# A change to a kernel

A Trainium2 kernel in raw Bass. Each change is traced through the code before it is run; then its result is given, and at the end why.

## The inputs

From the reference program:

~~~python
D_MODEL = 2048
BATCH = 1
SEQ = 256
DEPTH = 1
CHUNK = 64
EPS = 1e-5
SSD_EXPAND = 2
SSD_D_INNER = SSD_EXPAND * D_MODEL
SSD_HEAD_DIM = 64
SSD_HEADS = SSD_D_INNER // SSD_HEAD_DIM
SSD_GROUPS = 8
SSD_HEADS_PER_GROUP = SSD_HEADS // SSD_GROUPS
SSD_STATE = 128
SSD_CONV = 4
SSD_CONV_DIM = SSD_D_INNER + 2 * SSD_GROUPS * SSD_STATE
MLA_HEADS = 16
MLA_Q_RANK = 512
MLA_KV_RANK = 512
MLA_NOPE = 128
MLA_ROPE = 64
MLA_V = 128
MLA_QK = MLA_NOPE + MLA_ROPE
ROPE_THETA = 10000.0
Q_BLOCK = 128
N_BRANCH = 2
PEER_HEADS = 8
PEER_N_KEYS = 128
PEER_EXPERTS = PEER_N_KEYS * PEER_N_KEYS
PEER_TOPK = 16
PEER_D_KEY = 256
PEER_HALF = PEER_D_KEY // 2
PEER_TOKEN_BLOCK = 128
DEEPNORM_ALPHA = (2 * DEPTH) ** 0.25
DEEPNORM_BETA = (8 * DEPTH) ** -0.25
IN_WIDTHS = (SSD_D_INNER, SSD_CONV_DIM, SSD_HEADS, MLA_Q_RANK, MLA_KV_RANK, MLA_ROPE, N_BRANCH * D_MODEL)
IN_DIM = sum(IN_WIDTHS)
IN_OFFSETS = tuple(int(v) for v in np.cumsum(IN_WIDTHS)[:-1])
~~~

The reference program's inputs, by name, type and shape:

~~~text
x: float32 [1, 256, 2048]
c: float32 [1, 2048]
positions: int32 [1, 256]
w_ada: float32 [1, 2048, 12288]
b_ada: float32 [1, 12288]
w_in: float32 [1, 2048, 15488]
b_gate: float32 [1, 4096]
conv_w: float32 [1, 4, 6144]
conv_b: float32 [1, 6144]
dt_bias: float32 [1, 64]
A_log: float32 [1, 64]
D_skip: float32 [1, 64]
ssd_norm_w: float32 [1, 4096]
w_ssd_out: float32 [1, 4096, 2048]
q_norm_w: float32 [1, 512]
w_uq: float32 [1, 512, 3072]
kv_norm_w: float32 [1, 512]
w_ukv: float32 [1, 512, 4096]
w_mla_out: float32 [1, 2048, 2048]
w_mix_out: float32 [1, 2048, 2048]
ln1_g: float32 [1, 2048]
ln1_b: float32 [1, 2048]
peer_w_q: float32 [1, 2048, 2048]
peer_keys_1: float32 [1, 128, 128]
peer_keys_2: float32 [1, 128, 128]
peer_u: float32 [1, 16384, 2048]
peer_v: float32 [1, 16384, 2048]
ln2_g: float32 [1, 2048]
ln2_b: float32 [1, 2048]
~~~

## The kernel

This version passes the check below. Parts that the changes do not touch are left out, as marked.

~~~python
import math
from contextlib import ExitStack
import numpy as np
import concourse.bass as bass
from concourse import mybir
F32 = mybir.dt.float32
F32R = mybir.dt.float32r
U32 = mybir.dt.uint32
I32 = mybir.dt.int32
ALU = mybir.AluOpType
ACT = mybir.ActivationFunctionType
AX_X = mybir.AxisListType.X
ds = bass.ds
P = 128
D = 2048
SEQ = 256
BLK = SEQ // P
DC = D // P
EPS = 1e-5
SSD_IN = 2 * D
HEADS = 64
HD = 64
GROUPS = 8
HG = HEADS // GROUPS
CONV_DIM = SSD_IN + 2 * GROUPS * P
CT = CONV_DIM // P
MLA_HEADS = 16
RANK = 512
RC = RANK // P
NOPE, ROPE, MV = 128, 64, 128
PEER_HEADS, KEYS, TOPK = 8, 128, 16
ALPHA = 2 ** 0.25
SCALE = (NOPE + ROPE) ** -0.5
W = 512
SBUF_START = 16384 - 32
QH, KVH = NOPE + ROPE, NOPE + MV
COL_Z = 0
COL_X = SSD_IN
COL_B = COL_X + SSD_IN
COL_C = COL_B + GROUPS * P
COL_DT = SSD_IN + CONV_DIM
COL_QA = COL_DT + HEADS
# ... lines 43 to 48 stand in the diff
COLS_T1, COLS_T2 = 120, 248
PC_CW = (0, 48, COLS_T1, COLS_T1 + 48)
PC_C, PC_QN, PC_KVN = 96, 112, 116
PC_NW, PC_CB, PC_BG, PC_ADA = COLS_T1 + 96, COLS_T2, COLS_T2 + 48, COLS_T2 + 80
COLS_ALL = 360
U_LOW = 0
U_ATT, N_ATT = 10, 8
U_MLA, N_MLA = 42, 8
U_SSD, N_SSD = 58, 20
U_G0, N_G0 = 138, 8
U_SO, N_SO = 154, 16
U_MIX, N_MIX = 186, 8
# ... lines 61 to 66 stand in the diff
    c[:, C_ID:C_ID + P] = np.eye(P)
    c[:, C_UP:C_UP + P] = r[:, None] <= r[None, :]
    c[:, C_ST:C_ST + P] = r[:, None] > r[None, :]
    c[:, C_ONE:C_ONE + P] = 1.0
    c[0, C_MK + 192:C_MK + 256] = -1e30
    c[0, C_MQ:C_MQ + 64] = 1.0
    c[:, C_IOTA:C_IOTA + TOPK] = np.arange(TOPK)
    c[:, C_FREQ:C_FREQ + 32] = (10000.0 ** (-np.arange(0, ROPE, 2) / ROPE)).astype(np.float32)
    c[:, C_EPS] = EPS
    return c
class Steps:
    def __init__(self, eng, sem):
        self.eng, self.sem, self.n, self.trips = eng, sem, 0, 0
    def step(self, ins):
        self.n += 1
        ins.then_inc(self.sem, 1)
    def wait(self, but=0):
        self.eng.wait_ge(self.sem, self.trips + self.n - but)
    def link(self, ins):
        self.step(ins)
        self.wait()
    def enter(self, i, per, first=0):
        self.trips, self.per, self.at = i * per - first * per, per, self.n
# ... lines 90 to 92 left out
def build(nc, a, out, stop="all"):
    ctx = ExitStack()
    with ctx:
        KB = 1024
        def at(name, offset, shape, dt=F32):
            return nc.alloc_sbuf_tensor_at(name, shape, dt, offset=SBUF_START + int(offset))
        small = [160]
        def sm(name, shape, dt=F32):
# ... lines 101 to 104 left out
        def sem(name):
            return ctx.enter_context(nc.semaphore(name))
        con = sm("con", [P, C_ALL])
        cols = sm("cols", [P, COLS_ALL])
        csil = sm("csil", [P, DC])
        adacol = sm("adacol", [P, 2 * DC])
        dtb = sm("dtb", [P, HEADS])
        anegA = sm("anegA", [P, HEADS])
        dskip = sm("dskip", [P, HEADS])
# ... lines 114 to 117 left out
        cos2 = sm("cos2", [P, BLK, ROPE])
        sin2 = sm("sin2", [P, BLK, ROPE])
        keysT = sm("keysT", [P, 2, KEYS])
        st = sm("st", [P, 64])
        acc = sm("acc", [P, 2, W])
# ... lines 123 to 129 left out
        h_hi = at("h_hi", 78 * KB, [P, DC, SEQ], F32R)
        h_lo = at("h_lo", 94 * KB, [P, DC, SEQ], F32R)
# ... lines 132 to 136 left out
        xnT = at("xnT", 142 * KB, [P, DC, SEQ])
        oT = at("oT", 126 * KB, [P, DC, SEQ])
        cqT_hi = at("cqT_hi", 142 * KB, [P, RC, SEQ], F32R)
        cqT_lo = at("cqT_lo", 146 * KB, [P, RC, SEQ], F32R)
        ckT_hi = at("ckT_hi", 150 * KB, [P, RC, SEQ], F32R)
        ckT_lo = at("ckT_lo", 154 * KB, [P, RC, SEQ], F32R)
        yT = at("yT", 126 * KB, [P, 2 * DC, SEQ])
        yT_lo = at("yT_lo", 126 * KB, [P, 2 * DC, SEQ], F32R)
        mx_hi = at("mx_hi", 126 * KB, [P, DC, SEQ], F32R)
        mx_lo = at("mx_lo", 142 * KB, [P, DC, SEQ], F32R)
# ... lines 147 to 152 stand in the diff
        krows = at("krows", 160 * KB, [P, 2, KEYS])
        posi = at("posi", 161 * KB, [P, BLK], I32)
        posf = at("posf", 161 * KB + 32, [P, BLK])
        ang = at("ang", 161 * KB + 64, [P, BLK, 32])
        turn = at("turn", 161 * KB + 512, [P, BLK, 32])
        angs = at("angs", 162 * KB, [P, 2, BLK, 32])
        cn = at("cn", 158 * KB, [P, BLK, RANK])
        junk = at("junk", 162 * KB, [P, RANK])
        sp = [at(f"sp{j}", 166 * KB + 512 * j, [P, BLK, HEADS]) for j in range(6)]
        krt = at("krt", 170 * KB, [P, BLK, ROPE])
        krs = at("krs", 170 * KB + 512, [P, BLK, ROPE])
# ... lines 164 to 223 left out
        ps = ctx.enter_context(nc.psum_tensor("ps", [P, 2, 2, W], F32))
        aux = ctx.enter_context(nc.psum_tensor("aux", [P, 4, W], F32))
        auxf = aux[:, :, :].rearrange("p b n -> p (b n)")
        psf = ps[:, :, :, :].rearrange("p a b n -> p (a b n)")
        raw_full = [sem(f"raw_full{j}") for j in range(4)]
        hi_ready = sem("hi_ready")
        lo_ready = sem("lo_ready")
        pe_used = sem("pe_used")
        params_in = sem("params_in")
# ... lines 233 to 238 stand in the diff
        ada2_used = sem("ada2_used")
        ada3_full = [sem(f"ada3_full{j}") for j in range(2)]
# ... lines 241 to 248 left out
        c_ready = sem("c_ready")
        x_normed = sem("x_normed")
        x_turned = sem("x_turned")
        xT_ready = sem("xT_ready")
        angles_ready = sem("angles_ready")
        sines_ready = sem("sines_ready")
        h_full = sem("h_full")
        h_hi_ready = sem("h_hi_ready")
        h_ready = sem("h_ready")
        sumsq_ready = sem("sumsq_ready")
# ... lines 259 to 261 left out
        cn_split = sem("cn_split")
# ... lines 263 to 341 left out
        held = sem("held")
        dve_step = sem("dve_step")
# ... lines 344 to 355 stand in the diff
        def on(phase):
            return order.index(phase) <= upto
        last_unit = {"setup": U_LOW, "low": U_ATT, "att": U_MLA, "mla": U_SSD, "ssd": U_G0, "g0": U_SO,
                     "so": U_MIX, "mix": U_WQ, "h2": U_WQ, "wq": U_END, "all": U_END}[stop]
# ... lines 360 to 363 left out
        def _(sp_):
            def load(base, j, i, per, src):
                n = base + j
                sp_.wait_ge(lo_ready, i * per + (n + 1))
                sp_.sem_inc(held, 1)
                kcs, width = src.shape[1:]
                dst = raw[:, n % 4, :, 0:width] if kcs == 4 else \
                    raw[:, n % 4].rearrange("p a b -> p (a b)")[:, 0:kcs * width].rearrange(
                        "p (kc n) -> p kc n", kc=kcs)
# ... lines 373 to 461 stand in the diff
                    sp_.dma_start(out[0, b * P:(b + 1) * P, :], fin[:, :]).then_inc(out_done, 16)
                sp_.wait_ge(out_done, 16 * BLK)
        @block.tensor
        def _(pe):
            mm = nc.tensor.matmul
            def wait_unit(base, j, i, per):
                pe.wait_ge(lo_ready, i * per + (base + j + 5))
            def token_unit(base, j, i, per, x_hi, x_lo, k0, klast, outs, width=W, kcs=4, used=True):
                wait_unit(base, j, i, per)
                n = (base + j) % 2
                hi, lo = whi[:, n], wlo[:, n]
                if kcs != 4:
                    hi, lo = (w.rearrange("p a b -> p (a b)")[:, 0:kcs * width].rearrange(
                        "p (kc n) -> p kc n", kc=kcs) for w in (hi, lo))
                for kc in range(kcs):
                    k = k0 + kc
                    for b in range(BLK):
                        t = slice(b * P, b * P + P)
                        mm(outs[b], x_hi[:, k, t], hi[:, kc, 0:width], start=(k == 0), stop=False)
                        mm(outs[b], x_lo[:, k, t], hi[:, kc, 0:width], start=False, stop=False)
                        last = mm(outs[b], x_hi[:, k, t], lo[:, kc, 0:width], start=False, stop=(k == klast))
                if used:
                    last.then_inc(pe_used, 1)
            def channel_unit(base, j, i, per, x_hi, x_lo, k0, klast, tiles, kcs=4, used=True, width=P):
                wait_unit(base, j, i, per)
                n = (base + j) % 2
                hi, lo = whi[:, n], wlo[:, n]
                if kcs != 4:
                    hi, lo = (w.rearrange("p a b -> p (a b)")[:, 0:kcs * width].rearrange(
# ... lines 491 to 502 left out
            pe.sem_inc(pe_used, 2)
            pe.sem_inc(diff_done, 2)
            pe.sem_inc(acc_summed, 2)
            pe.wait_ge(params_in, 16 * 18)
            for j, (first, n) in enumerate(((0, COLS_T1), (COLS_T1, P), (COLS_T2, COLS_ALL - COLS_T2))):
                last = nc.tensor.transpose(aux[:, 0, first:first + n], rows[0:n, j, :], ident[0:n, 0:n])
            last.then_inc(rows_turned, 1)
# ... lines 510 to 515 stand in the diff
                if r >= 2:
                    pe.wait_ge(xT_ready, r - 1)
# ... lines 518 to 534 stand in the diff
                    pe.wait_ge(cn_ready, s + 1)
                    for t in range(RC):
                        for b in range(BLK):
                            last = nc.tensor.transpose(
# ... lines 539 to 557 stand in the diff
                        last = nc.tensor.transpose(aux[:, b, 64 * k:64 * k + 64], dk[:, k, b * P:b * P + P],
                                                   ident[0:64, 0:64])
# ... lines 560 to 565 left out
            if on("att"):
                pe.wait_ge(cn_split, 2)
# ... lines 568 to 762 left out
        def _(act):
            F = nc.scalar.activation
            S = Steps(act, act_step)
            def hi(base, j, i, per, cols_=W):
                n = base + j
                act.wait_ge(raw_full[n % 4], full_count(base, j, i, per))
                act.wait_ge(pe_used, i * per + (n + 1))
                F(whi[:, n % 2, :, 0:cols_], raw[:, n % 4, :, 0:cols_], ACT.Copy).then_inc(hi_ready, 1)
            def hi_flat(base, j, i, per, count):
                n = base + j
                act.wait_ge(raw_full[n % 4], full_count(base, j, i, per))
                act.wait_ge(pe_used, i * per + (n + 1))
                F(whi[:, n % 2].rearrange("p a b -> p (a b)")[:, 0:count],
                  raw[:, n % 4].rearrange("p a b -> p (a b)")[:, 0:count], ACT.Copy).then_inc(hi_ready, 1)
            def slab_done(base, j, i, per):
                act.wait_ge(pe_used, i * per + (base + j + 3))
            def root(dst, src, scale):
                F(dst, src, ACT.Sqrt, bias=con[:, C_EPS:C_EPS + 1], scale=scale).then_inc(std_ready, 1)
# ... lines 781 to 786 stand in the diff
            F(anegA[:, :], anegA[:, :], ACT.Exp).then_inc(neg_a, 1)
            for b in range(BLK):
                norm_root(b + 1)
# ... lines 790 to 806 stand in the diff
                        if s or b:
                            act.wait_ge(sumsq_ready, 2 * s + b)
                        F(junk[:, :], ps[:, s, b, :], ACT.Square, accum_out=st[:, 32 + 2 * s + b:33 + 2 * s + b])\
# ... lines 810 to 812 left out
                def split_cn(s, norm_col, dst):
                    act.wait_ge(cn_turned, s + 1)
# ... lines 815 to 831 stand in the diff
                    hi(U_ATT, k, 0, 0)
                    if k == 0:
                        split_cn(1, PC_KVN, ckT_hi)
# ... lines 835 to 837 left out
                F(kpeT[:, :], aux[:, 3, 0:SEQ], ACT.Copy).then_inc(kpe_read, 1)
            act.sem_inc(row_stored, 16)
            def ada2_bias(slab):
                act.wait_ge(row_stored, slab * 16 + 16)
                nc.scalar.dma_start(adarow[:, :], a["b_ada"][:, ds(slab * W + ADA1 * W, W)]).then_inc(bias_in, 16)
            def ada2_store(slab):
                act.wait_ge(row_ready, slab + 2)
                nc.scalar.dma_start(ada_rows[:, ds(slab * W, W)], adarow[:, :]).then_inc(row_stored, 16)
            if on("att"):
                with act.Fori(0, 4) as i:
# ... lines 848 to 852 left out
                    F(qr[:, :, :, :].rearrange("p b h n -> p (b h n)"), ps[:, 0, 0, :], ACT.Copy).then_inc(qr_copied, 1)
# ... lines 854 to 857 left out
                    F(vt[:, 0, :], aux[:, 0, :], ACT.Copy).then_inc(att_evac_a, 1)
# ... lines 859 to 1035 left out
        def _(dve):
# ... lines 1037 to 1039 left out
            def lo(base, j, i, per, cols_=W):
                n = base + j
                dve.wait_ge(hi_ready, i * per + (n + 1))
                V.tensor_tensor(wlo[:, n % 2, :, 0:cols_], raw[:, n % 4, :, 0:cols_],
                                whi[:, n % 2, :, 0:cols_].bitcast(F32), ALU.subtract).then_inc(lo_ready, 1)
            def lo_flat(base, j, i, per, count):
# ... lines 1046 to 1048 left out
                V.tensor_tensor(flat(wlo[:, n % 2]), flat(raw[:, n % 4]), flat(whi[:, n % 2]).bitcast(F32),
                                ALU.subtract).then_inc(lo_ready, 1)
            def slab_done(base, j, i, per):
                dve.wait_ge(pe_used, i * per + (base + j + 3))
# ... lines 1053 to 1061 left out
            def normalise(dst, src, number):
                stats(src)
                moments()
# ... lines 1065 to 1071 stand in the diff
            dve.sem_inc(row_used, ROWS)
            dve.wait_ge(rows_turned, 1)
# ... lines 1074 to 1080 stand in the diff
                    if k == 0:
                        last = V.tensor_scalar(acc_, tile[:, kc, :], csil[:, k:k + 1], None, ALU.mult)
                    else:
                        last = V.scalar_tensor_tensor(acc_, tile[:, kc, :], csil[:, k:k + 1], acc_, ALU.mult, ALU.add)
# ... lines 1085 to 1104 stand in the diff
            S.wait()
            c1 = 6.28125
            c2 = float(np.float32(np.round((2 * math.pi - c1) * 2 ** 21) / 2 ** 21))
            c3 = float(np.float32(2 * math.pi - c1 - c2))
            for k in range(2):
                link(V.tensor_scalar(turn[:, :, :], ang[:, :, :], 1 / (2 * math.pi), 0.25 * k, ALU.mult, ALU.add))
                link(V.tensor_scalar(turn[:, :, :], turn[:, :, :], 12582912.0, None, ALU.add))
                link(V.tensor_scalar(turn[:, :, :], turn[:, :, :], 12582912.0, None, ALU.subtract))
                src = ang
                for c in (c1, c2, c3):
                    link(V.scalar_tensor_tensor(angs[:, k], turn[:, :, :], -c, src[:, :, :] if src is ang else src,
                                                ALU.mult, ALU.add))
                    src = angs[:, k]
# ... lines 1118 to 1147 stand in the diff
                        dve.wait_ge(ada3_full[e], (slab - ADA_SSD) * 64 + 16 * (q + 1))
                    else:
                        dve.wait_ge(ada2_full[j % 4], slab * 32 + 16 * (j // 4 + 1))
# ... lines 1151 to 1161 stand in the diff
                    rsqrt(st[:, 36 + 2 * s:38 + 2 * s], s + 3)
                    if s:
                        dve.wait_ge(cn_turned, s)
                    for b in range(BLK):
                        last = V.tensor_scalar(cn[:, b, :], ps[:, s, b, :], st[:, 36 + 2 * s + b:37 + 2 * s + b],
                                               None, ALU.mult)
                        S.step(last) if b == 0 else last.then_inc(cn_ready, 1)
                def split_cn(s, norm_col, dst_hi, dst_lo):
                    for t in range(RC):
                        dve.wait_ge(cn_hi_ready, RC * s + (t | 1) + 1)
                        last = V.scalar_tensor_tensor(
                            dst_lo[:, t, :], auxf[:, 1024 * s + t * SEQ:1024 * s + (t + 1) * SEQ],
# ... lines 1174 to 1190 stand in the diff
                dve.wait_ge(dk_turned, 2)
                bc = dtb[:, :].unsqueeze(1).broadcast_to([P, BLK, HEADS])
                link(V.tensor_tensor(sp[0][:, :, :], aux[:, 0:2, 0:HEADS], bc, ALU.add))
                link(V.tensor_scalar(sp[1][:, :, :], sp[0][:, :, :], -1.0, None, ALU.mult))
                V.tensor_tensor(sp[2][:, :, :], sp[0][:, :, :], sp[1][:, :, :], ALU.min).then_inc(sp_x, 1)
                dve.wait_ge(sines_ready, 4)
                S.step(V.tensor_tensor(krt[:, :, :], aux[:, 0:2, 64:128], cos2[:, :, :], ALU.mult))
                V.tensor_tensor(krs[:, :, :], aux[:, 0:2, 64:128], sin2[:, :, :], ALU.mult).then_inc(b_free, 1)
                dve.wait_ge(b_free, 1)
                S.wait()
                for e in range(2):
                    S.step(V.tensor_tensor(kpe2[:, :, e, 0:32], krt[:, :, 0:32], krs[:, :, 32:64], ALU.subtract))
                    last = V.tensor_tensor(kpe2[:, :, e, 32:64], krs[:, :, 0:32], krt[:, :, 32:64], ALU.add)
                    S.step(last) if e == 0 else last.then_inc(kpe_ready, 1)
# ... lines 1205 to 1268 left out
            if on("mla"):
# ... lines 1270 to 1274 left out
                with dve.Fori(0, 2) as i:
                    S.enter(i, 4 + 2 * (DC - 1))
                    for s in range(2):
                        slab = i * 2 + (ADA_MLA + s)
# ... lines 1279 to 1288 left out
            if on("ssd"):
                SSD_STEPS = 25 + DC - 1
                def ssd_pair(i, first):
                    for g in range(2):
                        u = 10 * g
                        grp = i * 2 + g
                        slab = grp + ADA_SSD
# ... lines 1296 to 1495 left out
            if on("all"):
                dve.wait_ge(ln2_in, 32)
                dve.wait_ge(qT_a, 4)
                for b in range(BLK):
# ... lines 1500 to 1539 left out
                    V.tensor_tensor(fin[:, :], fin[:, :], ln2[:, 1, :], ALU.add).then_inc(fin_ready, 1)
        @block.gpsimd
        def _(pool):
            G = nc.gpsimd
            S = Steps(pool, pool_step)
            def ada2(slab, q, in_ssd=False):
                for e in range(2):
                    j = 2 * q + e
                    if in_ssd:
                        pool.wait_ge(ada3_used, (slab - ADA_SSD) * 8 + (j + 1))
# ... lines 1550 to 1559 stand in the diff
            if on("ssd"):
                pool.wait_ge(ada2_used, 4 + 8 * ADA_SSD)
                pool.wait_ge(decay_ready, 1)
                pool.wait_ge(params_in, 16 * 18)
                pool.wait_ge(pe_used, U_SSD + 2)
# ... lines 1565 to 1594 left out
            if on("mix"):
# ... lines 1596 to 1603 left out
                for k, n in enumerate(("ln1_g", "ln1_b")):
                    G.dma_start(ln1[:, k, :], a[n].broadcast_to([P, D])).then_inc(res_in, 16)
            if on("h2"):
                pool.wait_ge(ada_in_ready, 16 * 4)
                G.tensor_scalar(scale2, scale2, 1.0, None, ALU.add).then_inc(scale_plus, 1)
            if on("all"):
                pool.wait_ge(h2_ready, BLK)
                for k, n in enumerate(("ln2_g", "ln2_b")):
                    G.dma_start(ln2[:, k, :], a[n].broadcast_to([P, D])).then_inc(ln2_in, 16)
                for b in range(BLK):
                    base = b * PEER_HEADS * 2 * TOPK
                    def pair(i):
                        for k in range(2):
                            pool.wait_ge(expert_ready, i * 2 + (PEER_HEADS * b + k + 1))
                            for s, table in enumerate(("peer_u", "peer_v")):
                                for e in range(TOPK):
                                    r = base + (2 * k + s) * TOPK + e
                                    if b == 0 and r in (0, 1):
                                        pool.wait_ge(lo_ready, U_END + 3 + r)
# ... lines 1623 to 1625 left out
                                    pool.sem_inc(held, 1)
                                    G.indirect_dma_start(
                                        out=rrow[:, r % ROWS, :], out_offset=None, in_=a[table][0],
                                        in_offset=bass.IndirectOffsetOnAxis(ap=eid[:, k, e:e + 1], axis=0))\
                                        .then_inc(row_full[r % ROWS], 16)
# ... lines 1631 to 1646 stand in the diff
    build(nc, aps, out)
    result = run_bass_kernel_spmd(nc, [arrays], core_ids=[0])
    return result.results[0]["out"]
~~~

## The check

Each version is built for the chip and then run in the instruction-level simulator with its race detector on. The run must end, and the outputs must be finite and agree with the reference within bounds. A version can fail by a data race, a semaphore race, a deadlock, NaN or inf, wrong values, a read of memory that it has not written, or a refusal by the build. The simulator fills memory that was never written with NaN and refuses most reads of bytes that still belong to an earlier tile. The race detector takes semaphore waits and drains, with what follows from them, as order. Queue order serves between TensorE's matmuls and transposes, except in the row-tile case below; on another engine it does not order a compute instruction's write after an earlier compute instruction's read, whatever the distance. It also counts as data races, when nothing orders them, two engines on one PSUM bank and 32-partition quadrant, reads included; two matmuls from different row tiles of one tiling mode into one bank and quadrant; and two Pool instructions in which different Q7 cores both read or both write the same 16 partitions, the cores being counted from each operand's start partition. A wait on an engine's compute instruction covers its earlier compute instructions. Most reads of SBUF or PSUM bytes last written under another tensor's name are refused, padding included.

## Change 1, to the kernel above

~~~diff
--- before.py
+++ after.py
@@ -43,6 +43,8 @@
 COL_KVA = COL_QA + RANK
 COL_KR = COL_KVA + RANK
 COL_G = COL_KR + ROPE
+COL_END = COL_G + 2 * D
+S_Z, S_X, S_LOW, S_G = 0, 8, 16, 18
 C_ID, C_UP, C_ST, C_ONE, C_MK, C_MQ, C_IOTA, C_FREQ = 0, 128, 256, 384, 512, 768, 896, 912
 C_EPS = 944
 C_ALL = 945
@@ -61,6 +63,7 @@
 U_WQ, N_WQ = 202, 8
 U_END = 218
 ADA1, ADA_MLA, ADA_SSD, ADA_ALL = 8, 4, 8, 16
+QUARTERS, ADA_V = 4, 7
 def constants():
     c = np.zeros((P, C_ALL), np.float32)
     r = np.arange(P)
@@ -147,6 +150,7 @@
         h2_hi = at("h2_hi", 126 * KB, [P, DC, SEQ], F32R)
         h2_lo = at("h2_lo", 142 * KB, [P, DC, SEQ], F32R)
         ada_in = at("ada_in", 174 * KB, [P, 4, 4, W])
+        ada1_acc = at("ada1_acc", 110 * KB, [P, 2, 2 * W])
         ada2_in = at("ada2_in", 190 * KB, [P, 4, 2, W])
         adarow = at("adarow", 206 * KB, [1, W])
         rows = at("rows", 158 * KB, [P, 3, P])
@@ -233,6 +237,7 @@
         x_loaded = sem("x_loaded")
         ada_full = [sem(f"ada_full{j}") for j in range(4)]
         ada_used = sem("ada_used")
+        ada_pe_used = sem("ada_pe_used")
         acc_ready = sem("acc_ready")
         acc_summed = sem("acc_summed")
         ada2_full = [sem(f"ada2_full{j}") for j in range(4)]
@@ -344,12 +349,8 @@
         act_step = sem("act_step")
         pool_step = sem("pool_step")
         probe_done = sem("probe_done")
-        def kview(w):
-            return w[0].rearrange("(kc p) n -> p kc n", p=P)
-        w_ada, w_in = kview(a["w_ada"]), kview(a["w_in"])
-        w_uq, w_ukv = kview(a["w_uq"]), kview(a["w_ukv"])
-        w_so, w_mo = kview(a["w_ssd_out"]), kview(a["w_mla_out"])
-        w_mix, w_pq = kview(a["w_mix_out"]), kview(a["peer_w_q"])
+        def unit(name, u, kcs=4):
+            return a[name][ds(u * P, P), :].rearrange("p (kc n) -> p kc n", kc=kcs)
         ada_rows = nc.dram_tensor("ada_rows", (1, ADA_ALL * W), F32, kind="Internal").ap()
         order = ["setup", "low", "att", "mla", "ssd", "g0", "so", "mix", "h2", "wq", "all"]
         upto = order.index(stop)
@@ -373,89 +374,69 @@
                 sp_.dma_start(dst, src).then_inc(raw_full[n % 4], 16)
             def small_in(dst, src):
                 sp_.dma_start(dst, src).then_inc(params_in, 16)
-            def rowsof(ap, first, n):
-                return ap.rearrange("a (r p) -> (a r) p", p=P)[first:first + n, :]
-            small_in(rows[PC_C:PC_C + DC, 0, :], rowsof(a["c"], 0, DC))
-            for j in range(4):
-                small_in(rows[48 * (j % 2):48 * (j % 2) + 48, j // 2, :], rowsof(a["conv_w"][0], j * CT, CT))
-            small_in(rows[PC_QN:PC_QN + RC, 0, :], rowsof(a["q_norm_w"], 0, RC))
-            small_in(rows[PC_KVN:PC_KVN + RC, 0, :], rowsof(a["kv_norm_w"], 0, RC))
-            small_in(rows[96:96 + 2 * DC, 1, :], rowsof(a["ssd_norm_w"], 0, 2 * DC))
-            small_in(rows[0:CT, 2, :], rowsof(a["conv_b"], 0, CT))
-            small_in(rows[CT:CT + 2 * DC, 2, :], rowsof(a["b_gate"], 0, 2 * DC))
-            small_in(rows[CT + 2 * DC:CT + 4 * DC, 2, :], rowsof(a["b_ada"], 0, 2 * DC))
             small_in(con[:, :], a["consts"])
-            small_in(krows[:, 0, :], a["peer_keys_1"][0])
-            small_in(krows[:, 1, :], a["peer_keys_2"][0])
-            with nc.allow_non_contiguous_dma(reason="256 positions, one for each token"):
-                small_in(posi[:, :], a["positions"].rearrange("b (t p) -> p (b t)", p=P))
-            small_in(dtb[:, :], a["dt_bias"].broadcast_to([P, HEADS]))
-            small_in(anegA[:, :], a["A_log"].broadcast_to([P, HEADS]))
-            small_in(dskip[:, :], a["D_skip"].broadcast_to([P, HEADS]))
-            def ada1_unit(i, u):
-                sp_.wait_ge(ada_used, i * 8 + (u + 1))
-                sp_.sem_inc(held, 1)
-                sp_.dma_start(ada_in[:, u % 4], w_ada[:, 4 * (u % 4):4 * (u % 4) + 4, ds(i * 2 * W + (u // 4) * W, W)])\
-                    .then_inc(ada_full[u % 4], 16)
-            for u in range(4):
-                ada1_unit(0, u)
             for b in range(BLK):
                 sp_.dma_start(x_in[:, b, :], a["x"][0, b * P:(b + 1) * P, :]).then_inc(x_loaded, 16)
-            for u in range(4, 8):
-                ada1_unit(0, u)
-            with sp_.Fori(1, 4) as i:
-                for u in range(8):
-                    ada1_unit(i, u)
+            def ada1_chunk(q, j):
+                n = 8 * q + j
+                if n >= 4:
+                    q0, j0 = divmod(n - 4, 8)
+                    if j0 < ADA_V:
+                        sp_.wait_ge(ada_used, q0 * ADA_V + j0 + 1)
+                    else:
+                        sp_.wait_ge(ada_pe_used, q0 * (8 - ADA_V) + j0 - ADA_V + 1)
+                sp_.dma_start(ada_in[:, n % 4], unit("p_ada1", n)).then_inc(ada_full[n % 4], 16)
+            for q in range(QUARTERS):
+                for j in range(8):
+                    ada1_chunk(q, j)
+                    if q and j == 0:
+                        for s in range(2):
+                            load(U_LOW, 2 * (q - 1) + s, 0, 0, unit("p_in", S_LOW * 4 + 4 * s + q - 1))
             if on("low"):
-                for s, col in enumerate((COL_QA, COL_KVA)):
-                    for q in range(4):
-                        load(U_LOW, 4 * s + q, 0, 0, w_in[:, 4 * q:4 * q + 4, col:col + W])
-                for k, col in enumerate((COL_DT, COL_KR)):
-                    load(U_LOW, 8 + k, 0, 0, w_in[:, :, col:col + 64])
+                for s in range(2):
+                    load(U_LOW, 6 + s, 0, 0, unit("p_in", S_LOW * 4 + 4 * s + 3))
+                for k in range(2):
+                    load(U_LOW, 8 + k, 0, 0, unit("p_dk", k, DC))
             if on("att"):
                 with sp_.Fori(0, 4) as i:
                     for k in range(2):
-                        load(U_ATT, k, i, N_ATT, w_uq[:, :, ds(i * 4 * QH + k * 2 * QH, 2 * QH)])
+                        load(U_ATT, k, i, N_ATT, unit("p_uq", i * 2 + k))
                     for k in range(2):
-                        load(U_ATT, 2 + k, i, N_ATT, w_ukv[:, :, ds(i * 4 * KVH + k * 2 * KVH, 2 * KVH)])
+                        load(U_ATT, 2 + k, i, N_ATT, unit("p_ukv", i * 2 + k))
                     for q in range(4):
-                        load(U_ATT, 4 + q, i, N_ATT, w_in[:, 4 * q:4 * q + 4, ds(i * W + (COL_G + D), W)])
+                        load(U_ATT, 4 + q, i, N_ATT, unit("p_in", i * 4 + ((S_G + 4) * 4 + q)))
             if on("mla"):
                 with sp_.Fori(0, 2) as i:
                     for u in range(8):
-                        load(U_MLA, u, i, N_MLA, w_mo[:, 4 * (u % 4):4 * (u % 4) + 4, ds(i * 2 * W + (u // 4) * W, W)])
+                        load(U_MLA, u, i, N_MLA, unit("p_mo", i * 8 + u))
             if on("ssd"):
                 with sp_.Fori(0, 4) as i:
                     for g in range(2):
                         for q in range(4):
-                            load(U_SSD, 10 * g + q, i, N_SSD,
-                                 w_in[:, 4 * q:4 * q + 4, ds(i * 2 * W + (COL_X + g * W), W)])
-                        for k, col in enumerate((COL_B, COL_C)):
-                            load(U_SSD, 10 * g + 4 + k, i, N_SSD, w_in[:, :, ds(i * 2 * P + (col + g * P), P)])
+                            load(U_SSD, 10 * g + q, i, N_SSD, unit("p_in", i * 8 + ((S_X + g) * 4 + q)))
+                        for k in range(2):
+                            load(U_SSD, 10 * g + 4 + k, i, N_SSD, unit("p_bc", i * 2 + (GROUPS * k + g), DC))
                         for q in range(4):
-                            load(U_SSD, 10 * g + 6 + q, i, N_SSD,
-                                 w_in[:, 4 * q:4 * q + 4, ds(i * 2 * W + (COL_Z + g * W), W)])
+                            load(U_SSD, 10 * g + 6 + q, i, N_SSD, unit("p_in", i * 8 + ((S_Z + g) * 4 + q)))
             if on("g0"):
                 with sp_.Fori(0, 2) as i:
                     for u in range(8):
-                        load(U_G0, u, i, N_G0,
-                             w_in[:, 4 * (u % 4):4 * (u % 4) + 4, ds(i * 2 * W + COL_G + (u // 4) * W, W)])
+                        load(U_G0, u, i, N_G0, unit("p_in", i * 8 + (S_G * 4 + u)))
             if on("so"):
                 with sp_.Fori(0, 2) as i:
                     for u in range(16):
-                        load(U_SO, u, i, N_SO,
-                             w_so[:, 4 * (u % 8):4 * (u % 8) + 4, ds(i * 2 * W + (u // 8) * W, W)])
+                        load(U_SO, u, i, N_SO, unit("p_so", i * 16 + u))
             if on("mix"):
                 with sp_.Fori(0, 2) as i:
                     for u in range(8):
-                        load(U_MIX, u, i, N_MIX, w_mix[:, 4 * (u % 4):4 * (u % 4) + 4, ds(i * 2 * W + (u // 4) * W, W)])
+                        load(U_MIX, u, i, N_MIX, unit("p_mix", i * 8 + u))
             if on("wq"):
                 with sp_.Fori(0, 2) as i:
                     for u in range(8):
-                        load(U_WQ, u, i, N_WQ, w_pq[:, 4 * (u % 4):4 * (u % 4) + 4, ds(i * 2 * W + (u // 4) * W, W)])
+                        load(U_WQ, u, i, N_WQ, unit("p_pq", i * 8 + u))
             if not on("wq"):
                 for k in range(2):
-                    load(last_unit, k, 0, 0, w_in[:, 0:4, 0:W])
+                    load(last_unit, k, 0, 0, unit("p_in", k))
             if on("all"):
                 for b in range(BLK):
                     sp_.wait_ge(fin_ready, b + 1)
@@ -510,6 +491,25 @@
             for j in range(2):
                 last = nc.tensor.transpose(aux[:, 1, j * P:j * P + P], krows[:, j, :], ident)
             last.then_inc(rows_turned, 1)
+            ada_sum = aux[:, 3, :]
+            def ada1_rest(q):
+                for j in range(ADA_V, 8):
+                    n = 8 * q + j
+                    pe.wait_ge(ada_full[n % 4], 16 * (n // 4 + 1))
+                    for kc in range(2):
+                        for t in range(8):
+                            c = t * P
+                            last = mm(ada_sum[:, 8 * q + t:8 * q + t + 1],
+                                      ada_in[:, n % 4].rearrange("p a b -> p (a b)")[:, 2 * W * kc + c:2 * W * kc + c + P],
+                                      csil[:, 2 * j + kc:2 * j + kc + 1], start=(j == ADA_V and kc == 0 and t == 0),
+                                      stop=False, skip_group_check=True)
+                    last.then_inc(ada_pe_used, 1)
+            def ada1_sums(q):
+                pe.wait_ge(acc_ready, q + 1)
+                for t in range(8):
+                    last = mm(ada_sum[:, 8 * q + t:8 * q + t + 1], ada1_acc[:, q % 2, t * P:t * P + P],
+                              con[:, C_ONE:C_ONE + 1], start=False, stop=True, skip_group_check=True)
+                last.then_inc(acc_summed, 1)
             pe.wait_ge(x_normed, BLK)
             pe.wait_ge(cols_ready, 2)
             for r in range(4):
@@ -518,17 +518,14 @@
                 for k in range(4):
                     for b in range(BLK):
                         last = nc.tensor.transpose(
-                            aux[:, 2 * (r % 2) + k // 2, (k % 2) * SEQ + b * P:(k % 2) * SEQ + b * P + P],
+                            ps[:, r % 2, k // 2, (k % 2) * SEQ + b * P:(k % 2) * SEQ + b * P + P],
                             x_in[:, b, (4 * r + k) * P:(4 * r + k) * P + P], ident)
                 last.then_inc(x_turned, 1)
-            for k in range(ADA1):
-                pe.wait_ge(acc_ready, k + 1)
-                for t in range(4):
-                    last = mm(ps[:, 1, 1, 4 * k + t:4 * k + t + 1], acc[:, k % 2, t * P:t * P + P],
-                              con[:, C_ONE:C_ONE + 1], start=True, stop=True)
-                last.then_inc(acc_summed, 1)
+            pe.wait_ge(c_ready, 1)
+            ada1_rest(0)
+            ada1_sums(0)
             def sum_slab(bank, k, slab):
-                pe.wait_ge(acc_ready, ADA1 + 1 + slab)
+                pe.wait_ge(acc_ready, QUARTERS + 1 + slab)
                 mm(bank[0:1, :], con[:, C_ONE:C_ONE + 1], acc[:, k, :], start=True, stop=True).then_inc(acc_summed, 1)
             if on("low"):
                 def turn_cn(s):
@@ -539,19 +536,18 @@
                                 aux[:, 2 * s + t // 2, (t % 2) * SEQ + b * P:(t % 2) * SEQ + b * P + P],
                                 cn[:, b, t * P:t * P + P], ident)
                     last.then_inc(cn_turned, 1)
-                for s in range(2):
-                    for q in range(4):
-                        if s == 0:
-                            pe.wait_ge(h_ready, q + 1)
-                        token_unit(U_LOW, 4 * s + q, 0, 0, h_hi, h_lo, 4 * q, DC - 1,
+                for q in range(QUARTERS):
+                    pe.wait_ge(h_ready, q + 1)
+                    for s in range(2):
+                        token_unit(U_LOW, 2 * q + s, 0, 0, h_hi, h_lo, 4 * q, DC - 1,
                                    [ps[:, s, b, :] for b in range(BLK)])
-                        if (s, q) == (1, 2):
-                            turn_cn(0)
+                    if q + 1 < QUARTERS:
+                        ada1_rest(q + 1)
+                        ada1_sums(q + 1)
                 for k in range(2):
                     channel_unit(U_LOW, 8 + k, 0, 0, h_hi, h_lo, 0, DC - 1,
                                  [(ps[0:64, 0, k, 0:SEQ], 0, True)], kcs=DC, width=64)
-                    if k == 0:
-                        turn_cn(1)
+                    turn_cn(k)
                 for k in range(2):
                     pe.wait_ge(dk_copied, k + 1)
                     for b in range(BLK):
@@ -781,6 +777,26 @@
             def norm_root(number, b=0):
                 act.wait_ge(var_ready, number)
                 root(st[:, 46 + 4 * b:47 + 4 * b], st[:, 45 + 4 * b:46 + 4 * b], 1.0)
+            def small_in(dst, src):
+                nc.scalar.dma_start(dst, src).then_inc(params_in, 16)
+            def rowsof(ap, first, n):
+                return ap.rearrange("a (r p) -> (a r) p", p=P)[first:first + n, :]
+            small_in(rows[PC_C:PC_C + DC, 0, :], rowsof(a["c"], 0, DC))
+            for j in range(4):
+                small_in(rows[48 * (j % 2):48 * (j % 2) + 48, j // 2, :], rowsof(a["conv_w"][0], j * CT, CT))
+            small_in(rows[PC_QN:PC_QN + RC, 0, :], rowsof(a["q_norm_w"], 0, RC))
+            small_in(rows[PC_KVN:PC_KVN + RC, 0, :], rowsof(a["kv_norm_w"], 0, RC))
+            small_in(rows[96:96 + 2 * DC, 1, :], rowsof(a["ssd_norm_w"], 0, 2 * DC))
+            small_in(rows[0:CT, 2, :], rowsof(a["conv_b"], 0, CT))
+            small_in(rows[CT:CT + 2 * DC, 2, :], rowsof(a["b_gate"], 0, 2 * DC))
+            small_in(rows[CT + 2 * DC:CT + 4 * DC, 2, :], rowsof(a["b_ada"], 0, 2 * DC))
+            small_in(krows[:, 0, :], a["peer_keys_1"][0])
+            small_in(krows[:, 1, :], a["peer_keys_2"][0])
+            with nc.allow_non_contiguous_dma(reason="256 positions, one for each token"):
+                small_in(posi[:, :], a["positions"].rearrange("b (t p) -> p (b t)", p=P))
+            small_in(dtb[:, :], a["dt_bias"].broadcast_to([P, HEADS]))
+            small_in(anegA[:, :], a["A_log"].broadcast_to([P, HEADS]))
+            small_in(dskip[:, :], a["D_skip"].broadcast_to([P, HEADS]))
             act.wait_ge(cols_ready, 1)
             F(csil[:, :], cols[:, PC_C:PC_C + DC], ACT.Silu).then_inc(c_ready, 1)
             act.wait_ge(params_in, 16 * 18)
@@ -790,17 +806,12 @@
             for r in range(4):
                 act.wait_ge(x_turned, r + 1)
                 F(xnT[:, 4 * r:4 * r + 4, :].rearrange("p k t -> p (k t)"),
-                  auxf[:, 1024 * (r % 2):1024 * (r % 2) + 1024], ACT.Copy).then_inc(xT_ready, 1)
-            act.wait_ge(angles_ready, 1)
-            for k, tab_ in enumerate((sin2, cos2)):
-                for e in range(2):
-                    last = F(tab_[:, :, 32 * e:32 * e + 32], angs[:, k], ACT.Sin)
-                    last.then_inc(sines_ready, 1)
-            for u in range(2):
-                hi(U_LOW, u, 0, 0)
-            for q in range(4):
+                  psf[:, 1024 * (r % 2):1024 * (r % 2) + 1024], ACT.Copy).then_inc(xT_ready, 1)
+            for q in range(QUARTERS):
                 act.wait_ge(h_full, q + 1)
                 F(h_hi[:, 4 * q:4 * q + 4, :], xnT[:, 4 * q:4 * q + 4, :], ACT.Copy).then_inc(h_hi_ready, 1)
+                for s in range(2):
+                    hi(U_LOW, 2 * q + s, 0, 0)
             if on("low"):
                 def sumsq(s):
                     for b in range(BLK):
@@ -815,17 +826,17 @@
                     for t in range(RC):
                         F(dst[:, t, :], auxf[:, 1024 * s + t * SEQ:1024 * s + (t + 1) * SEQ], ACT.Copy,
                           scale=cols[:, norm_col + t:norm_col + t + 1]).then_inc(cn_hi_ready, 1)
-                for u in (2, 3, 4, 5):
-                    hi(U_LOW, u, 0, 0)
-                slab_done(U_LOW, 3, 0, 0)
+                slab_done(U_LOW, 6, 0, 0)
                 sumsq(0)
-                for u in (6, 7):
-                    hi(U_LOW, u, 0, 0)
                 hi_flat(U_LOW, 8, 0, 0, DC * 64)
-                split_cn(0, PC_QN, cqT_hi)
-                hi_flat(U_LOW, 9, 0, 0, DC * 64)
                 slab_done(U_LOW, 7, 0, 0)
                 sumsq(1)
+                hi_flat(U_LOW, 9, 0, 0, DC * 64)
+                act.wait_ge(angles_ready, 1)
+                for k, tab_ in enumerate((sin2, cos2)):
+                    for e in range(2):
+                        F(tab_[:, :, 32 * e:32 * e + 32], angs[:, k], ACT.Sin).then_inc(sines_ready, 1)
+                split_cn(0, PC_QN, cqT_hi)
                 for k in range(2):
                     slab_done(U_LOW, 8 + k, 0, 0)
                     F(dk[:, k, :], ps[0:64, 0, k, 0:SEQ], ACT.Copy).then_inc(dk_copied, 1)
@@ -1065,7 +1076,6 @@
                 rsqrt(st[:, 46:47], number)
                 return V.tensor_scalar(dst, src, st[:, 44:45], st[:, 46:47], ALU.subtract, ALU.mult)
             dve.sem_inc(lo_ready, 4)
-            dve.sem_inc(ada_used, 4)
             dve.sem_inc(ada2_used, 4)
             dve.sem_inc(ada3_used, 2)
             dve.sem_inc(row_ready, 1)
@@ -1074,7 +1084,6 @@
             V.tensor_copy(cols[:, :], aux[:, 0, 0:COLS_ALL]).then_inc(cols_ready, 1)
             dve.wait_ge(rows_turned, 2)
             V.tensor_copy(keysT[:, :, :].rearrange("p a b -> p (a b)"), aux[:, 1, 0:2 * KEYS]).then_inc(cols_ready, 1)
-            dve.wait_ge(c_ready, 1)
             def ada_rows_in(acc_, tile, k0, count, used=None):
                 for kc in range(count):
                     k = k0 + kc
@@ -1085,20 +1094,56 @@
                     if k < DC - 1:
                         link(last)
                 return last
-            def ada1_slab(k):
-                dve.wait_ge(acc_summed, k + 1)
-                for q in range(4):
-                    dve.wait_ge(ada_full[q], 16 * (k + 1))
-                    last = ada_rows_in(acc[:, k % 2, :], ada_in[:, q], 4 * q, 4)
-                    if q < 3:
+            def ada1_chunks(q, first, end):
+                if first == 0:
+                    dve.wait_ge(acc_summed, q + 1)
+                for j in range(first, end):
+                    n = 8 * q + j
+                    dve.wait_ge(ada_full[n % 4], 16 * (n // 4 + 1))
+                    tile = ada_in[:, n % 4].rearrange("p a b -> p (a b)")
+                    acc_ = ada1_acc[:, q % 2, :]
+                    for kc in range(2):
+                        k = 2 * j + kc
+                        src = tile[:, 2 * W * kc:2 * W * kc + 2 * W]
+                        if k == 0:
+                            last = V.tensor_scalar(acc_, src, csil[:, k:k + 1], None, ALU.mult)
+                        else:
+                            last = V.scalar_tensor_tensor(acc_, src, csil[:, k:k + 1], acc_, ALU.mult, ALU.add)
+                        if kc == 0:
+                            link(last)
+                    if j < ADA_V - 1:
+                        last.then_inc(ada_used, 1)
+                        dve.wait_ge(ada_used, q * ADA_V + j + 1)
+                    else:
+                        last.then_inc(acc_ready, 1)
+                        dve.wait_ge(acc_ready, q + 1)
                         dve.sem_inc(ada_used, 1)
-                last.then_inc(acc_ready, 1)
-                dve.wait_ge(acc_ready, k + 1)
-                dve.sem_inc(ada_used, 1)
-            ada1_slab(0)
+            def h_quarter(q):
+                dve.wait_ge(acc_summed, q + 3)
+                link(V.tensor_tensor(adacol[:, 4 * q:4 * q + 4], aux[:, 3, 8 * q:8 * q + 4],
+                                     cols[:, PC_ADA + 4 * q:PC_ADA + 4 * q + 4], ALU.add))
+                link(V.scalar_tensor_tensor(adacol[:, DC + 4 * q:DC + 4 * q + 4], aux[:, 3, 8 * q + 4:8 * q + 8], 1.0,
+                                            cols[:, PC_ADA + DC + 4 * q:PC_ADA + DC + 4 * q + 4], ALU.add, ALU.add))
+                dve.wait_ge(xT_ready, q + 1)
+                for k in range(4 * q, 4 * q + 4):
+                    last = V.tensor_scalar(xnT[:, k, :], xnT[:, k, :], adacol[:, DC + k:DC + k + 1],
+                                           adacol[:, k:k + 1], ALU.mult, ALU.add)
+                    S.step(last) if k % 4 < 3 else last.then_inc(h_full, 1)
+                dve.wait_ge(h_hi_ready, q + 1)
+                V.tensor_tensor(h_lo[:, 4 * q:4 * q + 4, :], xnT[:, 4 * q:4 * q + 4, :],
+                                h_hi[:, 4 * q:4 * q + 4, :].bitcast(F32), ALU.subtract).then_inc(h_ready, 1)
+                for s in range(2):
+                    lo(U_LOW, 2 * q + s, 0, 0)
             dve.wait_ge(x_loaded, 16 * BLK)
             for b in range(BLK):
                 normalise(x_in[:, b, :], x_in[:, b, :], b + 1).then_inc(x_normed, 1)
+            dve.wait_ge(c_ready, 1)
+            ada1_chunks(0, 0, ADA_V)
+            for q in range(1, QUARTERS):
+                ada1_chunks(q, 0, 3)
+                h_quarter(q - 1)
+                ada1_chunks(q, 3, ADA_V)
+            h_quarter(QUARTERS - 1)
             link(V.tensor_copy(posf[:, :], posi[:, :]))
             for b in range(BLK):
                 S.step(V.tensor_scalar(ang[:, b, :], con[:, C_FREQ:C_FREQ + 32], posf[:, b:b + 1], None, ALU.mult))
@@ -1118,30 +1163,9 @@
                 link(V.tensor_scalar(angs[:, k], angs[:, k], k * math.pi / 2, 3.1415925, ALU.add, ALU.min))
                 last = V.tensor_scalar(angs[:, k], angs[:, k], -3.1415925, None, ALU.max)
                 S.step(last) if k == 0 else last.then_inc(angles_ready, 1)
-            for k in range(1, ADA1):
-                ada1_slab(k)
-            dve.wait_ge(acc_summed, ADA1 + 2)
-            link(V.tensor_tensor(adacol[:, :], ps[:, 1, 1, 0:2 * DC], cols[:, PC_ADA:PC_ADA + 2 * DC], ALU.add))
-            link(V.tensor_scalar(adacol[:, DC:2 * DC], adacol[:, DC:2 * DC], 1.0, None, ALU.add))
-            dve.wait_ge(xT_ready, 4)
-            def h_low_part(q):
-                dve.wait_ge(h_hi_ready, q + 1)
-                V.tensor_tensor(h_lo[:, 4 * q:4 * q + 4, :], xnT[:, 4 * q:4 * q + 4, :],
-                                h_hi[:, 4 * q:4 * q + 4, :].bitcast(F32), ALU.subtract).then_inc(h_ready, 1)
-            for q in range(4):
-                for k in range(4 * q, 4 * q + 4):
-                    last = V.tensor_scalar(xnT[:, k, :], xnT[:, k, :], adacol[:, DC + k:DC + k + 1],
-                                           adacol[:, k:k + 1], ALU.mult, ALU.add)
-                    S.step(last) if k % 4 < 3 else last.then_inc(h_full, 1)
-                if q:
-                    h_low_part(q - 1)
-                if q == 1:
-                    lo(U_LOW, 0, 0, 0)
-            h_low_part(3)
-            lo(U_LOW, 1, 0, 0)
             def ada2(slab, q, in_ssd=False):
                 if q == 0:
-                    dve.wait_ge(acc_summed, slab + (ADA1 + 2))
+                    dve.wait_ge(acc_summed, slab + (QUARTERS + 2))
                 for e in range(2):
                     j = 2 * q + e
                     if in_ssd:
@@ -1151,11 +1175,11 @@
                     last = ada_rows_in(acc[:, 0, :], ada2_in[:, 2 + e if in_ssd else j % 4], 4 * q + 2 * e, 2)
                     if j == 7:
                         last.then_inc(acc_ready, 1)
-                        dve.wait_ge(acc_ready, slab + (ADA1 + 1))
+                        dve.wait_ge(acc_ready, slab + (QUARTERS + 1))
                     dve.sem_inc(ada3_used if in_ssd else ada2_used, 1)
             def ada2_row(bank, slab):
                 dve.wait_ge(bias_in, slab * 16 + 16)
-                dve.wait_ge(acc_summed, slab + (ADA1 + 3))
+                dve.wait_ge(acc_summed, slab + (QUARTERS + 3))
                 V.tensor_tensor(adarow[:, :], bank[0:1, :], adarow[:, :], ALU.add).then_inc(row_ready, 1)
             if on("low"):
                 def rms(s):
@@ -1174,17 +1198,13 @@
                             cols[:, norm_col + t:norm_col + t + 1], dst_hi[:, t, :].bitcast(F32),
                             ALU.mult, ALU.subtract)
                         S.step(last) if t < RC - 1 else last.then_inc(cn_split, 1)
-                for u in (2, 3, 4, 5):
-                    lo(U_LOW, u, 0, 0)
-                slab_done(U_LOW, 3, 0, 0)
+                slab_done(U_LOW, 6, 0, 0)
                 rms(0)
-                for u in (6, 7):
-                    lo(U_LOW, u, 0, 0)
                 lo_flat(U_LOW, 8, 0, 0, DC * 64)
-                split_cn(0, PC_QN, cqT_hi, cqT_lo)
                 lo_flat(U_LOW, 9, 0, 0, DC * 64)
                 slab_done(U_LOW, 7, 0, 0)
                 rms(1)
+                split_cn(0, PC_QN, cqT_hi, cqT_lo)
                 lo(U_ATT, 0, 0, 0)
                 split_cn(1, PC_KVN, ckT_hi, ckT_lo)
                 lo(U_ATT, 1, 0, 0)
@@ -1550,10 +1570,10 @@
                     else:
                         pool.wait_ge(ada2_used, slab * 8 + (j + 1))
                     G.dma_start(ada2_in[:, 2 + e if in_ssd else j % 4],
-                                w_ada[:, 2 * j:2 * j + 2, ds(slab * W + ADA1 * W, W)])\
+                                unit("p_ada", slab * 4 + q)[:, 2 * e:2 * e + 2, :])\
                         .then_inc(ada3_full[e] if in_ssd else ada2_full[j % 4], 16)
             if on("att"):
-                pool.wait_ge(lo_ready, 5)
+                pool.wait_ge(lo_ready, 4 + 7)
                 with pool.Fori(0, 8 if on("mla") else 4) as i:
                     for q in range(4):
                         ada2(i, q)
@@ -1631,16 +1651,31 @@
                     with pool.Fori(0, 4) as i:
                         pair(i)
     return nc
-INPUTS = ("x", "c", "positions", "w_ada", "b_ada", "w_in", "b_gate", "conv_w", "conv_b", "dt_bias", "A_log", "D_skip",
-          "ssd_norm_w", "w_ssd_out", "q_norm_w", "w_uq", "kv_norm_w", "w_ukv", "w_mla_out", "w_mix_out",
-          "ln1_g", "ln1_b", "peer_w_q", "peer_keys_1", "peer_keys_2", "peer_u", "peer_v", "ln2_g", "ln2_b")
+INPUTS = ("x", "c", "positions", "b_ada", "b_gate", "conv_w", "conv_b", "dt_bias", "A_log", "D_skip",
+          "ssd_norm_w", "q_norm_w", "kv_norm_w", "ln1_g", "ln1_b", "peer_keys_1", "peer_keys_2",
+          "peer_u", "peer_v", "ln2_g", "ln2_b")
+def packed(w, width=W, kcs=4):
+    k, n = w.shape
+    w = w.reshape(k // (kcs * P), kcs, P, n // width, width).transpose(3, 0, 2, 1, 4)
+    return np.ascontiguousarray(w).reshape(-1, kcs * width)
+def weights(inputs):
+    w = {n: np.asarray(inputs[n])[0] for n in ("w_ada", "w_in", "w_uq", "w_ukv", "w_ssd_out", "w_mla_out",
+                                               "w_mix_out", "peer_w_q")}
+    w_in = w["w_in"]
+    wide = np.concatenate([w_in[:, COL_Z:COL_B], w_in[:, COL_QA:COL_KR], w_in[:, COL_G:COL_END]], axis=1)
+    narrow = np.concatenate([w_in[:, COL_DT:COL_QA], w_in[:, COL_KR:COL_G]], axis=1)
+    first = w["w_ada"][:, :2 * D].reshape(D, 2, QUARTERS, W).transpose(0, 2, 1, 3).reshape(D, 2 * D)
+    return {"p_ada1": packed(first, 2 * W, 2), "p_ada": packed(w["w_ada"][:, 2 * D:]), "p_in": packed(wide), "p_bc": packed(w_in[:, COL_B:COL_DT], P, DC),
+            "p_dk": packed(narrow, 64, DC), "p_uq": packed(w["w_uq"], 2 * QH), "p_ukv": packed(w["w_ukv"], 2 * KVH),
+            "p_so": packed(w["w_ssd_out"]), "p_mo": packed(w["w_mla_out"]), "p_mix": packed(w["w_mix_out"]),
+            "p_pq": packed(w["peer_w_q"])}
 def kernel(**inputs):
     import concourse.bacc as bacc
     from concourse.bass_utils import run_bass_kernel_spmd
     nc = bacc.Bacc("TRN2", target_bir_lowering=False, num_devices=1)
     arrays, aps = {}, {}
-    for name in INPUTS + ("consts",):
-        x = constants() if name == "consts" else np.ascontiguousarray(inputs[name])
+    laid = {name: np.ascontiguousarray(inputs[name]) for name in INPUTS} | weights(inputs) | {"consts": constants()}
+    for name, x in laid.items():
         arrays[f"in_{name}"] = x
         aps[name] = nc.dram_tensor(f"in_{name}", x.shape, mybir.dt.from_np(x.dtype), kind="ExternalInput").ap()
     out = nc.dram_tensor("out", (1, SEQ, D), F32, kind="ExternalOutput").ap()
~~~

### Trace

1. The diff, hunk by hunk.
 - Constants: `COL_END`, `S_*`, `QUARTERS, ADA_V = 4, 7`.
 - Buffers: `ada1_acc` at 110 KB, 8 KB per partition. Semaphore `ada_pe_used` is new.
 - `unit(...)` replaces the `kview` views with packed DRAM rows.
 - SP: 17 small loads leave; `ada1_chunk(q, j)` fills `ada_in` slot n % 4; low units interleave by quarter.
 - PE: `ada1_rest` and `ada1_sums` use `aux[:, 3, :]`; x transposes move to `ps`; low units run (q, s) instead of (s, q).
 - ACT: gains the 17 small loads; the `Sin` block moves behind both `sumsq` calls.
 - DVE: `ada1_chunks`, `h_quarter`; the angle code moves behind `h_quarter(3)`; `split_cn(0)` moves behind `rms(1)`.
 - Pool: packed `p_ada`, and `lo_ready` wait 11 instead of 5.
 - Host: `packed`, `weights`, `laid`.

2. Do the parameter loads still total 18? SP issues `con`. ACT issues c 1, conv 4, two norms, ssd norm, conv_b, b_gate, b_ada (11 so far), keys 2, positions 1, three broadcasts: 17. The waits ask for `16 * 18`, the whole total, so mixing queues is harmless.

3. Is the packing right? For `p_ada1`, width 1024 and kcs 2 give row block 8q + j, with k = 2j + kc at flat column 1024·kc. DVE and PE slice exactly so, with `csil` column 2j + kc. The `first` permutation puts 512 shift columns and then 512 scale columns in each quarter; `aux` columns 8q..8q+3 and 8q+4..8q+7 go to `adacol` 4q and DC + 4q. `p_ada` starts at 2·D = 4096 = 8·W, matching the old offset. These agree.

4. Do the written bits survive in `aux` bank 3? For each q the first matmul of j = 7 has start. By the Trainium skill's PSUM page that clears bits over the bank but not data, so the earlier quarters' columns stay. Columns t = 1..7 find clear bits and overwrite; kc = 1 and the sums add. Each output covers 128 partitions, so all quadrants are covered.

5. Can PE write bank 3 while DVE reads it? `h_quarter(q)` reads after `acc_summed` q + 3. `ada1_rest(q + 1)` is issued behind `pe.wait_ge(h_ready, q + 1)`, and DVE raises that after the `adacol` reads. `turn_cn(1)` comes after the fourth `h_ready`. Ordered.

6. Does the ring deadlock? For n = 4, 8, 12 the waits are `ada_used` 1, 5, then 7 + 1 = 8 minus the quarter offset: n = 12 gives n - 4 = 8, so q0 = 1, j0 = 0 and the value 8. For n = 11, j0 = 7 gives `ada_pe_used` 1, raised by `ada1_rest(0)` before the low loop. For n = 16 the value is 12, reached by chunk (1, 4) after `h_quarter(0)`, whose units 0 and 1 were loaded just behind n = 8. For n = 19, `ada_pe_used` 2 needs units 0 and 1 and `h_ready` 1 on PE. Chunk (2, 3) is consumed only after `h_quarter(1)`, whose units 2 and 3 follow n = 16. For n = 31 the value is 3·7 + 4 = 25, reached after `h_quarter(2)`. No cycle.

7. Are the `ps` banks handed over? x round r uses pair r % 2; ACT's fourth copy precedes its `h_hi_ready`, and that precedes `h_ready` 1, which PE awaits before unit 0. At the end `slab_done(U_LOW, 6)` waits for 9 = 2 + 7, so units 0..6 are complete and `ps[:, 0]` is whole. Unit 8 rewrites bank (0, 0) only after `lo_ready` 13; DVE's `lo_flat(8)` stands behind `rms(0)`, and ACT's `hi_flat(8)` stands behind `sumsq(0)`. Closed.

8. Are `ada_in` slots 2 and 3 (190 to 206 KB) free for `ada2_in`? Pool waits `lo_ready` 11, which is 4 + 7, so `lo(6)` in `h_quarter(3)` has run. That quarter waited `acc_summed` 6, which covers PE's reads and every DVE chunk. Closed. Whether 110 to 118 KB is free for `ada1_acc` rests on lines 132-136, which are left out.

9. What did the moved `Sin` block protect? The scratch map reads:
 - `angs = at("angs", 162 * KB, [P, 2, BLK, 32])`: 128 elements, 512 bytes, 162 to 162.5 KB.
 - `junk = at("junk", 162 * KB, [P, RANK])`: 2048 bytes, 162 to 164 KB.
 So `angs` lies wholly inside `junk`. `junk` is written by `F(junk[:, :], ps[:, s, b, :], ACT.Square, ...)` in `sumsq`. In the old order ACT waited `angles_ready`, ran the four `Sin` reads and only later reached `sumsq(0)`, so the overlay had disjoint lifetimes.

10. Is that lifetime still disjoint? ACT's new order is `slab_done(U_LOW, 6, 0, 0)`, `sumsq(0)`, `hi_flat(8)`, `slab_done(7)`, `sumsq(1)`, `hi_flat(9)`, then `act.wait_ge(angles_ready, 1)` and `Sin`. DVE writes `angs` after `h_quarter(QUARTERS - 1)`, starting at the first `scalar_tensor_tensor(angs[:, k], ...)`, with no wait on ACT: its links wait on its own steps.

11. Could some chain order ACT's first `junk` write against DVE's `angs` writes? ACT's only gate is `pe_used` 9. Unit 6 on PE waits `h_ready` 4 and `lo_ready` 11, both raised inside `h_quarter(3)`, before the angle code. They show nothing about the angles being done. In the other direction, DVE's first wait on the low results is its own `slab_done(U_LOW, 6)`, behind the angle code. Hence the `Square` write over 162 to 164 KB and DVE's writes and reads of `angs` at 162 to 162.5 KB have no path either way. The engines run as independent streams joined only by semaphores, as the Trainium skill's architecture page says, so this is a write/write overlap between ACT and DVE that nothing orders.

12. Would a lucky timing save it? If DVE finishes first, `sumsq(0)` overwrites the angles before `Sin` reads them, as `sumsq(1)` may too. If ACT writes first, DVE's angles land on `junk` and `sumsq` may still be writing. `Sin` always follows both `sumsq` calls on ACT. A refused read under another name, or wrong sines, would be the later consequence; the unordered pair comes earlier, at the second of the two writes.

13. The neighbouring overlays: `posi`, `ang` and `turn` sit at 161 KB inside `cn` (158 to 162 KB). `cn` is written by `rms(0)` on DVE, behind linked angle steps, and `Sin` does not read them. `rows` and `krows` are last read before `cols_ready` 2. These hold.

14. Weighing: packing, ring counts, PSUM bits and bank handover close. The certain fault is the `junk`/`angs` overlay, opened by moving `Sin` behind `sumsq` and the angle code behind `h_quarter(3)`. The unordered ACT and DVE writes at 162 KB exist on every schedule and precede any bad `Sin` read. A data race is forecast; a refused stale read is the runner-up.

Verdict before the run: it fails with a data race (chance of passing: 4 in 100).

### Result

The version failed with a data race.

~~~text
RaceCondition: Single-core race (core 0)
WRITE(junk_98) without proper synchronization with prior op WRITE(angs_96) which is DVE instruction #119, but this WRITE is only synchronized with DVE instructions through #107.
Prior Instruction I-8926 : DVE TensorScalarPtr wait:S[dve_step]>=68 out=[dt.float32@angs_96_set:[[128, 128], [1, 64]]] in=[dt.float32@angs_96_set:[[128, 128], [1, 64]], -3.1415925] op0=AluOpType.max reverse0=False op1=AluOpType.bypass reverse1=False apply_transpose=False is_tensor_scalar_addr=False is_scalar_tensor_tensor=False is_tensor_tensor_scan=False negate_second_output=False  update:S[dve_step]++1
Current Instruction I-7409 : ACT Activation wait:S[pe_used]>=9 out=[dt.float32@junk_98_set:[[512, 128], [1, 512]], dt.float32@st_63_set+32:[[64, 128], [1, 1]]] in=[dt.float32@ps_set:[[2048, 128], [1, 512]], 0, 1, 0] func=ActivationFunctionType.Square  update:S[sumsq_ready]++1
~~~

## Trying a fix

Steps 9 to 11 found it: `junk_98` against `angs_96`, `pe_used` 9. Restored Sin-first order needs a `sines_ready` wait, since unit 6 cannot cover `Sin`. Also, `split_cn(0)` on DVE now follows `lo_flat(9)`, so PE's dk transposes into `aux` banks 0 and 1 need `cn_split` 1.

~~~diff
--- before.py
+++ after.py
@@ -549,4 +549,5 @@
                                  [(ps[0:64, 0, k, 0:SEQ], 0, True)], kcs=DC, width=64)
                     turn_cn(k)
+                pe.wait_ge(cn_split, 1)
                 for k in range(2):
                     pe.wait_ge(dk_copied, k + 1)
@@ -827,4 +828,9 @@
                         F(dst[:, t, :], auxf[:, 1024 * s + t * SEQ:1024 * s + (t + 1) * SEQ], ACT.Copy,
                           scale=cols[:, norm_col + t:norm_col + t + 1]).then_inc(cn_hi_ready, 1)
+                act.wait_ge(angles_ready, 1)
+                for k, tab_ in enumerate((sin2, cos2)):
+                    for e in range(2):
+                        F(tab_[:, :, 32 * e:32 * e + 32], angs[:, k], ACT.Sin).then_inc(sines_ready, 1)
+                act.wait_ge(sines_ready, 4)
                 slab_done(U_LOW, 6, 0, 0)
                 sumsq(0)
@@ -833,8 +839,4 @@
                 sumsq(1)
                 hi_flat(U_LOW, 9, 0, 0, DC * 64)
-                act.wait_ge(angles_ready, 1)
-                for k, tab_ in enumerate((sin2, cos2)):
-                    for e in range(2):
-                        F(tab_[:, :, 32 * e:32 * e + 32], angs[:, k], ACT.Sin).then_inc(sines_ready, 1)
                 split_cn(0, PC_QN, cqT_hi)
                 for k in range(2):
~~~

`angles_ready` orders DVE's angle writes before `Sin`, and `sines_ready` 4 orders the reads before `junk`. The angle code needs only ACT work already issued, so no cycle arises. `cn_split` 1 needs `cn_turned` 1 and rms(1), both served before PE's new wait. The remaining risk is the left-out lines: the end of `sumsq`, where a wait on DVE would deadlock behind `lo_flat(9)`, and the neighbours of `ada1_acc`. Chance of passing: 82 in 100.

The patched version passed the check.

The pass confirms that the two waits and the moved block together leave no race that the check finds; no run tested the `cn_split` hunk alone, and the patched version was not run on a chip. It cures the fault, but gives up the later place of `Sin`: `sumsq(0)` now waits for the angle code. Moving `angs` to 169 KB, between `sp5` and `krt`, would likely keep it, if left-out lines leave those bytes free.

## Why change 1 failed

The deciding rule is the check's: a write needs an order after an earlier write or read of the same bytes. The Trainium skill's architecture page agrees that engines are ordered only by semaphores. In the passing kernel ACT's wait for the angles and its four `Sin` reads stood before `sumsq(0)`, so the shared bytes had separate lifetimes. A chip would be harmed: in the order reported, `Square` destroys the angles before ACT's later `Sin` reads them.

The trace in hindsight. Steps 9 to 11 decided it: the 512-byte overlay, the moved `Sin`, and a PE gate that proves nothing about the angles. The message confirms that pair and gate.

False: step 14, where it says that bank handover closes. `aux` banks 0 and 1 were not traced. PE's `dk` transposes rewrite them behind `dk_copied`, an ACT signal, while `split_cn(0)` on DVE may still read them. Formerly PE's unit 9 covered those reads, because `lo_flat(9)` stood behind them. The first run stopped before it could reach this second unordered pair; the patched version orders it with `pe.wait_ge(cn_split, 1)`.

The ring, load and gate counts in steps 2, 6 and 7 recount correctly. Step 8 leaves 110 to 118 KB open because of left-out lines; the patched version keeps `ada1_acc` there and passed.

To carry over. When a change moves a reader of scratch or its producer on one engine, list every buffer at those bytes and every PSUM bank it reads, and find what now orders the next writer behind it: a semaphore wait, a drain, or what follows from them.
